# A change to a kernel

A Trainium2 kernel in raw Bass. Each change is traced through the code before it is run; then its result is given, and at the end why.

## The inputs

From the reference program:

~~~python
D_MODEL = 1024
BATCH = 1
SEQ = 256
DEPTH = 2
HEAD_DIM = 64
CONV_CH = 512
CONV_K = 3
FOX_HEADS = 8
FOX_WIDTH = FOX_HEADS * HEAD_DIM
EVEN_IN = 3 * CONV_CH + 3 * FOX_WIDTH + FOX_HEADS
Q_BLOCK = 128
NSA_GROUPS = 4
NSA_HPG = 4
NSA_HEADS = NSA_GROUPS * NSA_HPG
NSA_WIDTH = NSA_HEADS * HEAD_DIM
NSA_KV = NSA_GROUPS * HEAD_DIM
CMP_LEN = 32
CMP_STRIDE = 16
SLC_LEN = 64
SLC_TOPN = 16
WINDOW = 512
SLC_QCHUNK = 16
ODD_IN = NSA_WIDTH + 6 * NSA_KV + 3 * NSA_HEADS
REL_BUCKETS = 32
REL_MAX_DIST = 128
PEER_HEADS = 8
PEER_NKEYS = 128
PEER_EXPERTS = PEER_NKEYS * PEER_NKEYS
PEER_QDIM = 128
PEER_TOPK = 16
PEER_CHUNK = 128
N_EVEN = (DEPTH + 1) // 2
N_ODD = DEPTH // 2
EPS = 1e-6
NEG_INF = -1e30
FORCE_SCORE = 1e6
N_HEADS = D_MODEL // HEAD_DIM
SWA_Q_HEADS = N_HEADS // 2
SWA_KV_HEADS = max(1, SWA_Q_HEADS // 4)
MOBA_HEADS = N_HEADS - SWA_Q_HEADS
SWA_WIDTH = SWA_Q_HEADS * HEAD_DIM
SWA_KV_WIDTH = SWA_KV_HEADS * HEAD_DIM
MOBA_WIDTH = MOBA_HEADS * HEAD_DIM
def setup_inputs(seed=0):
    out = dict(first_inputs(seed))
    for name, value in second_inputs(seed + 1).items():
        if name != "x":
            out[name + "_2"] = value
    return out
def setup_inputs(seed=0):
    import zlib
    import numpy as np
    out = dict(_drawn_inputs(seed))
    spreads = {}
    factors = {'ada_b': 3.166,
     'even_q_g': 8.0,
     'even_k_g': 8.0,
     'odd_b_gate': 48.79,
     'odd_q_g': 8.0,
     'odd_k_g': 8.0,
     'odd_cmp_pos': 4.393,
     'ada_b_2': 2.764,
     'mix_b_in_2': 5.7,
     'attn_sinks_2': 4.736,
     'group_gain_2': 8.207,
     'rel_table': 4.234}
    for name, (base, spread) in spreads.items():
        noise = np.random.default_rng([zlib.crc32(name.encode()), seed]).standard_normal(out[name].shape)
        drawn = base * np.exp(spread * noise) if base else spread * noise
        out[name] = jnp.asarray(drawn.astype(out[name].dtype))
    for name, factor in factors.items():
        out[name] = (out[name] * factor).astype(out[name].dtype)
    return out
~~~

## The kernel

This version passes the check below. Parts that the changes do not touch are left out, as marked.

~~~python
import math
from contextlib import ExitStack
import numpy as np
import concourse.bass as bass
from concourse import mybir
F32 = mybir.dt.float32
F32R = mybir.dt.float32r
U32 = mybir.dt.uint32
ALU = mybir.AluOpType
ACT = mybir.ActivationFunctionType
AX = mybir.AxisListType
P = 128
S = 256
TT = S // P
D = 1024
KD = D // P
HD = 64
SCALE = HD ** -0.5
EPS = 1e-6
BIG = 1e30
FMAX = 3.0e38
UNIT = 1024
SLOTS = 4
FF = 2816
NF = FF // P
NE = 128
PH = 8
TOPK = 16
NCMP = 15
CMP_LEN = 32
GB = 4
# ... lines 32 to 39 stand in the diff
FIRST = 2 * KD
EARLY = 6 * KD
HYB_BANK = (1, 2, 4, 5, 6, 7, 1, 2)
ADA_FFN = EARLY + 96
NVEC = 30
TW = 384
_COLS = [("ident", P), ("ones", P), ("bd", P), ("iota", P), ("cmask", TW), ("rowmask", 1),
         ("adab", NVEC * KD), ("norm", 4 * KD), ("pre", 6 * KD), ("post", 6 * KD),
         ("convw", 12), ("bf", 1), ("fqg", 1), ("fkg", 1), ("nqg", 1), ("nkg", 3),
         ("pos", 2 * CMP_LEN), ("w2", 2 * P), ("keys", 2 * NE), ("bgate", 48),
         ("mixb", 2 * 13), ("gain", 2 * KD), ("sinks", 2 * 8)]
COL = {}
_at = 0
for _n, _w in _COLS:
    COL[_n] = (_at, _w)
    _at += _w
NPAR = _at
TAB = {"rel": (0, 16), "rel2": (16, 16), "hot": (32, 512), "mask": (544, 512), "mask2": (1056, 512)}
NTAB = 1568
MIX0_FILL = [(1,), (2,), (3, 4), (5,), (6, 7), (8,), (9, 10), (11,), ()]
MIX0_BANK = (0, 1, 6, 7)
MIX0_UNITS = 1 + 24 + 8
MIX1_UNITS = 15 + 6 + 8 + 8
MIX1_FILL = {0: (0,), 1: (1,), 2: (2,), 3: (3,), 4: (4,), 5: (5, 6), 6: (7,), 7: (8,), 8: (9,), 9: (10,), 10: (14, 11),
             11: (12, 15, 20), 12: (13, 21), 13: (22,), 14: (16, 23), 15: (24, 30), 16: (25,), 17: (26,), 18: (27,), 19: (31,)}
MIX1_COMPRESS = (4, 6, 8, 9, 10, 11, 12, 13)
MIX1_BLOCKS = [(1, 0), (1, 1), (2, 0), (2, 1), (0, 0), (0, 1), (1, 2), (2, 2), (0, 2), (1, 3), (2, 3), (0, 3)]
PIECE0 = 22
PEER_UNITS = 8 + 2 * NE
FFN_UNITS = 3 * NF
HYB_UNITS = 2 + 16 + 8
HYB_SPLIT = 12 + 8
PHASES = ["mix0", "peer0", "mix1", "peer1", "ffn0", "hyb0", "ffn1", "ffn2", "hyb1", "ffn3"]
_SIZE = {"mix0": MIX0_UNITS, "mix1": MIX1_UNITS, "peer": PEER_UNITS, "ffn": FFN_UNITS, "hyb": HYB_UNITS}
def phase_units(name):
    return _SIZE[name] if name in _SIZE else _SIZE[name[:-1]]
def program(nc, xT, par, tab, vrow, cond, ada, stream, outT, upto=None):
    phases = PHASES[:upto]
    start = {}
    units = 0
    for ph in phases:
        start[ph] = units
        units += phase_units(ph)
    att0 = {"mix0": 0, "mix1": 8, "hyb0": 8 + 48, "hyb1": 8 + 48 + 16}
    pair0 = {"mix0": 1, "mix1": 5, "hyb0": 13, "hyb1": 21}
    bias0 = {"hyb0": 0, "hyb1": 4}
    hn0 = {"mix0": 0, "mix1": 8}
    split0, nsplit = {}, 0
    for ph in PHASES:
# ... lines 89 to 101 left out
    with ExitStack() as ctx:
# ... lines 103 to 113 left out
        ps = [ctx.enter_context(nc.psum_tensor(f"ps{i}", [P, 512], F32)) for i in range(8)]
# ... lines 115 to 122 left out
        arena = sb("arena", [P, NE, S])
# ... lines 124 to 126 left out
        flat = arena[:].rearrange("p a b -> p (a b)")
# ... lines 128 to 199 left out
        hparts = over("hidden_parts", "arena", [P, 2, NF, S], sum_at)
# ... lines 201 to 218 left out
        gel = [ps[6 + k][:, 0:S] for k in range(2)]
# ... lines 220 to 227 left out
        og = over("gained_outputs", "arena", [P, 2, KD, S], og_at)
        ahi = over("expert_high", "pick", [P, 2, S])
# ... lines 230 to 282 left out
        o_read = sem("o_read")
        bias_in = [sem(f"bias_in{e}") for e in range(2)]
        kv_out = sem("kv_out")
        kv_raw = sem("kv_raw")
        blk_ready = sem("blk_ready")
        cmp_h = sem("cmp_h")
        cmp_mm = sem("cmp_mm")
        cmp_vc = sem("cmp_vc")
        y_part = sem("y_part")
        y_taken = sem("y_taken")
        gate_z = sem("gate_z")
        gate_s = sem("gate_s")
        gate_ready = sem("gate_ready")
        og_ready = sem("og_ready")
        og_low = sem("og_low")
        osq_ready = sem("osq_ready")
        og_sum = sem("og_sum")
        og_std = sem("og_std")
        y_mixed = sem("y_mixed")
        h_free = sem("h_free")
        y_bank = sem("y_bank")
        pq_ready = sem("pq_ready")
        ps_ready = sem("ps_ready")
        ps_read = sem("ps_read")
        gelu_ready = sem("gelu_ready")
        rexp_in = sem("rexp_in")
        rexp_out = sem("rexp_out")
        route_ready = sem("route_ready")
        routeT_ready = sem("routeT_ready")
        routeT_read = sem("routeT_read")
        column_ready = sem("column_ready")
        gates_split = sem("gates_split")
        ones_ready = sem("ones_ready")
        unit_mult = sem("unit_mult")
        x_saved = sem("x_saved")
        x_back = sem("x_back")
        hot_ready = sem("hot_ready")
        hot2_ready = sem("hot2_ready")
        g_ready = sem("g_ready")
        g_read = sem("g_read")
        out_done = sem("out_done")
        xhi_ready = sem("xhi_ready")
        xlo_ready = sem("xlo_ready")
        whi_ready = sem("whi_ready")
        wlo_ready = sem("wlo_ready")
        ahi_ready = sem("ahi_ready")
        alo_ready = sem("alo_ready")
        hhi_ready = sem("hhi_ready")
        hlo_ready = sem("hlo_ready")
# ... lines 332 to 337 stand in the diff
        def cmp_cols(tt):
            o = (1 - tt) * P + CMP_LEN - 1
            return slice(o, o + 16 * (NCMP - 1) + 1, 16)
        def full_cols(tt):
            return slice(0, P) if tt == 0 else slice(P, TW)
        mix1_insts = [dict(kind=kind, i=i, half=half, f=f, chunk=2 * i + half)
                      for kind, i in MIX1_BLOCKS for half in range(2) for f in range(2)]
        def slot_of(unit):
            return ring[:, unit % SLOTS, :].rearrange("p (k n) -> p k n", k=KD)
        def wait_unit(pe, unit, it=0, per=0):
            pe.wait_ge(loaded[unit % SLOTS], it * (per // SLOTS * 16) + 16 * (unit // SLOTS + 1))
        def parts_of(unit, n):
            return whi[:, n % 2, :], wlo[:, unit % SLOTS, :]
        def wait_used(eng, unit, it=0, per=0):
            eng.wait_ge(unit_done, it * per + unit + 1)
        def wait_alone(eng, semaphore, value):
            eng.wait_ge(semaphore, value)
            eng.sem_inc(passed, 1)
        block = ctx.enter_context(nc.Block())
        @block.sync
        def _(sp):
            sp.dma_start(cond_early, cond[0:1, 0:D].to_broadcast([P, D])).then_inc(c_in, 16)
            for k in range(FIRST // 2):
                sp.dma_start(ada_start[:, 2 * k:2 * k + 2, :],
                             ada[2 * k:2 * k + 2].rearrange("u p n -> p u n")).then_inc(ada_first[k], 16)
                if k == 1:
                    sp.dma_start(x[:], xT).then_inc(params_in, 16)
                if k == 3:
                    sp.dma_start(prm[:], par).then_inc(params_in, 16)
                    sp.dma_start(tabs[0:32, :], tab).then_inc(params_in, 16)
            for u in range(SLOTS):
                sp.dma_start(ring[:, u], stream[u]).then_inc(loaded[u], 16)
            rounds = units // SLOTS
            with sp.Fori(1, rounds) as i:
                for s in range(SLOTS):
                    sp.wait_ge(unit_done, i * SLOTS + (s - SLOTS + 1))
                    sp.dma_start(ring[:, s], stream[i * SLOTS + s]).then_inc(loaded[s], 16)
            for u in range(rounds * SLOTS, units):
                sp.wait_ge(unit_done, u - SLOTS + 1)
                sp.dma_start(ring[:, u % SLOTS], stream[u]).then_inc(loaded[u % SLOTS], 16)
            sp.wait_ge(x_ready, KD * len(phases))
            sp.dma_start(outT, x[:]).then_inc(out_done, 16)
            sp.wait_ge(out_done, 16)
        @block.tensor
        def _(pe):
            def products(out, unit, rhs, it=0, per=0, m=P, h_from=None, freed=None):
                w = slot_of(unit)
                wait_unit(pe, unit, it, per)
                for kt in range(KD):
# ... lines 387 to 512 left out
            def spread_t(unit, n, a, it, per, first, last):
                hi, lo = parts_of(unit, n)
                pe.wait_ge(whi_ready, it * per + (n + 1))
                pe.wait_ge(ahi_ready, it * per + (a + 1))
                for tt in range(TT):
                    toks = slice(tt * P, (tt + 1) * P)
                    for c, (act_part, w) in enumerate(((ahi, hi), (ahi, lo), (alo, hi))):
# ... lines 520 to 836 left out
            def peer(ph, l, u):
# ... lines 838 to 841 left out
                query(0)
                for hd in range(PH):
                    if hd + 1 < PH:
                        query(hd + 1)
                    pe.wait_ge(pq_ready, PH * l + hd + 1)
                    if hd >= 2:
                        pe.wait_ge(ps_read, PH * l + hd - 1)
                    for tt in range(TT):
                        for half in range(2):
                            rows_ = slice(half * HD, half * HD + HD)
                            mm = pe.matmul(ps[2 + 2 * (hd % 2) + half][:, tt * P:(tt + 1) * P],
                                           pq[rows_, hd % 2, tt * P:(tt + 1) * P], keys[rows_, :],
                                           start=True, stop=True)
                    mm.then_inc(ps_ready, 1)
                u += PH
                n = split0[ph] - NPLAIN
                for e in range(NPLAIN):
                    pe.wait_ge(gelu_ready, NE * l + e + 1)
                    products(ps[e % 2][:, 0:S], u + e, h, freed=h_free if e == NPLAIN - 1 else None)
                def expert(k, it=0, per=0):
                    pe.wait_ge(gelu_ready, it * per + (NE * l + k + 1))
                    products_split(ps[k % 2][:, 0:S], u + k, n + k, xhi, xlo, it, per)
                def expert_first(k):
                    out = ps[k % 2][:, 0:S]
                    hi, lo = (w.rearrange("p (k n) -> p k n", k=KD) for w in parts_of(u + k, n + k))
                    pe.wait_ge(gelu_ready, NE * l + k + 1)
                    pe.wait_ge(xhi_ready, xhi0[ph] + 4)
                    pe.wait_ge(wlo_ready, n + k + 1)
                    for kt in range(KD):
                        pe.matmul(out, hi[:, kt, :], xhi[:, kt, :], start=(kt == 0), stop=False)
                        pe.matmul(out, lo[:, kt, :], xhi[:, kt, :], start=False, stop=False)
                    for kt in range(KD):
                        if kt % 2 == 0:
                            pe.wait_ge(xlo_ready, xlo0[ph] + kt // 2 + 1)
                        mm = pe.matmul(out, hi[:, kt, :], xlo[:, kt, :], start=False, stop=(kt == KD - 1))
                    mm.then_inc(unit_done, 1)
                def gate(g, it=0, per=0):
                    pe.wait_ge(hot_ready, it * per + (S // 4 * l + g + 3))
                    pe.wait_ge(hot2_ready, it * per + (S // 4 * l + g + 1))
                    pe.wait_ge(g_read, it * per + (S // 4 * l + g + 3))
                    for t in range(4):
                        out = ps[4 + g % 2][:, t * NE:(t + 1) * NE]
                        pe.matmul(out, hot[:, g % 2, 2, t, :], hot[:, g % 2, 0, t, :], start=True, stop=False)
                        mm = pe.matmul(out, hot[:, g % 2, 2, t, :], hot[:, g % 2, 1, t, :], start=False, stop=True)
                    mm.then_inc(g_ready, 1)
                expert_first(NPLAIN)
                for k in range(NPLAIN + 1, NPLAIN + 4):
                    expert(k)
                with pe.Fori(0, (DIRECT - NPLAIN) // 4 - 1) as i:
# ... lines 891 to 897 stand in the diff
                                mm = pe.transpose(out[:, tt * P:(tt + 1) * P], r_out[:, tt, w, :], ident)
                        mm.then_inc(routeT_ready, 1)
                    expert(k)
                with pe.Fori(0, SINGLE // 4) as i:
                    for e in range(4):
                        expert(DIRECT + BEFORE + e, i, 4)
# ... lines 904 to 910 stand in the diff
                for k in range(4):
                    spread_t(u + k, n + k, a + k, 0, 0, k == 0, False)
                with pe.Fori(0, NE // 4 - 2) as i:
                    for k in range(4, 8):
                        spread_t(u + k, n + k, a + k, i, 4, False, False)
                for k in range(NE - 4, NE):
                    spread_t(u + k, n + k, a + k, 0, 0, False, k == NE - 1)
                for b in range(2):
                    pe.wait_ge(y_act, 2 * l + b + 1)
                    pe.wait_ge(y_dve, 2 * l + b + 1)
                    for k in range(4 * b, 4 * b + 4):
                        for tt in range(TT):
                            c0 = (k % 2) * S + tt * P
                            mm = pe.transpose(ps[k // 2][:, c0:c0 + P], ysb[:, tt, k * P:(k + 1) * P], ident)
                        if k % 2:
                            mm.then_inc(y_turned, 1)
            pe.wait_ge(params_in, 48)
            for ph in phases:
                after_normed = norm_no[ph] > 4
                if after_normed:
                    busy(4)
                    pe.wait_ge(std_ready, norm_no[ph])
                    busy(13)
                if ph != "peer1":
                    sum_squares(norm_no[ph], 2 if after_normed else 0)
                if ph != "mix0":
                    busy(13, ps[3] if after_normed else ps[4])
                if ph == "mix0":
                    pe.wait_ge(tab_ready, 1)
                    for a, name in enumerate(("rel", "rel2")):
                        c0, w = TAB[name]
                        h0 = TAB["hot"][0]
                        mm = pe.matmul(ps[2 + a][0:16, :], tabs[0:32, c0:c0 + w], tabs[0:32, h0:h0 + 512],
                                       start=True, stop=True)
                    mm.then_inc(tab_read, 1)
                u = start[ph]
                if ph == "mix0":
                    mix0(u)
                elif ph == "mix1":
                    mix1(u)
                elif ph.startswith("peer"):
                    peer(ph, int(ph[-1]), u)
                elif ph.startswith("ffn"):
                    ffn(ph, int(ph[-1]), u)
                else:
                    hyb(ph, int(ph[-1]), u)
                if norm_no[ph] >= 4:
                    sum_pairs(norm_no[ph] + 1)
        @block.scalar
        def _(act):
            def high(unit, n, it=0, per=0):
                hi, _ = parts_of(unit, n)
                wait_unit(act, unit, it, per)
                nc.scalar.copy(hi, ring[:, unit % SLOTS, :]).then_inc(whi_ready, 1)
# ... lines 965 to 967 left out
            def norm_in(no, ph):
# ... lines 969 to 979 left out
                elif ph.startswith("peer"):
                    have(ACT.Gelu_apprx_tanh)
# ... lines 982 to 1026 left out
            def turned(g, k, inst):
                act.wait_ge(t_ready, g + k + 1)
                if inst["kind"] == "cmp":
                    c = nc.scalar.copy(pt[0:NCMP, k % 2, 0:S], ps[6 + k % 2][0:NCMP, 0:S])
                else:
                    c = nc.scalar.copy(pt[:, k % 2, :], ps[6 + k % 2][:, 0:TW])
# ... lines 1033 to 1041 left out
            def mix0(u):
# ... lines 1043 to 1052 left out
                def values(r):
                    wait_used(act, u + r)
                    nc.scalar.copy(v_sb[:, 2 * r:2 * r + 2, :],
# ... lines 1056 to 1063 left out
                def conv(r):
# ... lines 1065 to 1067 left out
                    nc.scalar.copy(ccs, ps[(3 * r) % 2][:, 0:S]).then_inc(conv_c, 1)
# ... lines 1069 to 1079 left out
            def mix1(u):
# ... lines 1081 to 1087 left out
                for n in range(2):
                    wait_used(act, u + 8 + n)
                    nc.scalar.copy(v_sb[:, 2 * n:2 * n + 2, :],
# ... lines 1091 to 1103 left out
                def turned1(k):
                    act.wait_ge(t_ready, g + k + 1)
                    if mix1_insts[k]["kind"] == 0:
                        c = nc.scalar.copy(pt[0:NCMP, k % 2, 0:S], ps[4 + k % 3][0:NCMP, 0:S])
                    else:
                        c = nc.scalar.copy(pt[:, k % 2, :], ps[4 + k % 3][:, 0:TW])
                    c.then_inc(pt_ready, 1)
                def filled(j):
                    if j < 4:
                        wait_used(act, u + j)
                        nc.scalar.copy(kcv[:, j, :], ps[2 + j % 2][:, 0:S]).then_inc(kv_raw, 1)
                    elif j in (5, 7):
                        wait_used(act, u + j)
                        nc.scalar.copy(v_sb[:, j - 1:j + 1, :],
                                       ps[2 + j // 7][:, 0:S].rearrange("p (a b) -> p a b", a=2)).then_inc(kv_out, 1)
                    elif j in (9, 13):
                        wait_used(act, u + j)
                        nc.scalar.activation(chid[:, j // 13, 0:2 * NCMP], ps[7][:, 0:2 * NCMP],
                                             ACT.Gelu_apprx_tanh).then_inc(cmp_h, 1)
# ... lines 1123 to 1131 left out
                    elif j == 16:
                        act.wait_ge(cmp_mm, 2)
                        nc.scalar.copy(vc_sb[0:NCMP, :, :], ps[3][0:NCMP, 0:2 * P].rearrange("p (a b) -> p a b", a=2)).then_inc(cmp_vc, 1)
                    elif j in (23, 27):
# ... lines 1136 to 1138 left out
                        nc.scalar.copy(qs_all[:, 4 + 2 * p:6 + 2 * p, :], raw)
# ... lines 1140 to 1155 left out
            def hyb(ph, l, u):
                n = split0[ph]
                act.drain()
                for q in range(4):
                    nc.scalar.copy(xparts[:, 0, 2 * q:2 * q + 2, :], hT[:, 2 * q:2 * q + 2, :]).then_inc(xhi_ready, 1)
                high(u + 3, n)
                wait_used(act, u + 1)
                nc.scalar.copy(v_sb[:, 2:4, :], ps[2][:, 0:S].rearrange("p (a b) -> p a b", a=2)).then_inc(v_ready, 1)
                wait_used(act, u + 2)
                nc.scalar.copy(v_sb[:, 0:2, :], ps[0][:, 0:S].rearrange("p (a b) -> p a b", a=2)).then_inc(v_ready, 1)
# ... lines 1166 to 1176 left out
                for i in range(4):
# ... lines 1178 to 1193 left out
                    if i < 3:
                        wait_used(act, b + 3)
                        e = 4 * ((i + 1) % 2)
                        nc.scalar.copy(v_sb[:, e:e + 2, :], ps[0][:, 0:S].rearrange("p (a b) -> p a b", a=2)).then_inc(v_ready, 1)
# ... lines 1198 to 1208 left out
                for j in range(2, KD):
                    if j == 4:
                        act.wait_ge(og_sum, l + 1)
                        nc.scalar.activation(conv_t[:, :, :], ps[0][:].rearrange("p (a b) -> p a b", a=2), ACT.Sqrt, bias=eps,
                                             scale=1.0 / 512).then_inc(og_std, 1)
                    wait_used(act, u + j - 2)
                    high(u + j, n + j)
            def ffn(ph, no, u):
                n = split0[ph]
                if no == 0:
                    act.wait_ge(c_late_in, 16 * 3)
                    nc.scalar.activation(cond_ffn, cond_ffn, ACT.Silu).then_inc(c_ready, 1)
                with act.Fori(0, NF // 2) as i:
                    for e in range(2):
                        g, k = u + 2 * e, n + 2 * e
                        wait_used(act, g, i, 4)
                        high(g + 2, k + 2, i, 4)
                        nc.scalar.activation(sl[:, e, :], ps[2 * e][:, 0:S], ACT.Silu).then_inc(silu_ready, 1)
                        wait_used(act, g + 1, i, 4)
                        high(g + 3, k + 3, i, 4)
                        act.wait_ge(ffn_h, i * 2 + (NF * no + e + 3))
                        nc.scalar.copy(hparts[:, 0, i * 2 + e, :], hid[:, e, :]).then_inc(hhi_ready, 1)
                u, n = u + 2 * NF, n + 2 * NF
                with act.Fori(0, 5) as i:
                    for e in range(4):
                        wait_used(act, u + e, i, 4)
                        high(u + e + 2, n + e + 2, i, 4)
            def peer(ph, l, u):
                for hd in range(PH):
                    wait_used(act, u + hd)
                    if hd >= 2:
                        act.wait_ge(ps_ready, PH * l + hd - 1)
                    nc.scalar.copy(pq[:, hd % 2, :], ps[hd % 2][:, 0:S]).then_inc(pq_ready, 1)
                    act.wait_ge(ps_ready, PH * l + hd + 1)
                    for half in range(2):
                        c = nc.scalar.copy(score[:, :, 2 * hd + half, :],
                                           ps[2 + 2 * (hd % 2) + half][:, 0:S].rearrange("p (t n) -> p t n", t=TT))
                    c.then_inc(ps_read, 1)
                u += PH
                n = split0[ph] - NPLAIN
                act.wait_ge(x_saved, 16 * (l + 1))
                for q in range(4):
                    nc.scalar.copy(xhi[:, 2 * q:2 * q + 2, :], hT[:, 2 * q:2 * q + 2, :]).then_inc(xhi_ready, 1)
                def gelu(j):
                    wait_used(act, u + j)
                    if j >= NPLAIN - 2:
                        high(u + j + 2, n + j + 2)
                    nc.scalar.activation(arena[:, j, :], ps[j % 2][:, 0:S], ACT.Gelu_apprx_tanh).then_inc(gelu_ready, 1)
                def gelu_aside(j, it=0, per=0):
# ... lines 1258 to 1264 stand in the diff
                    for t in range(4):
                        nc.scalar.activation(hot[:, g % 2, 2, t, :], iota, ACT.Square, bias=oT4[:, 0, it + g // 4, g % 4, t:t + 1])
                    act.drain()
                    nc.scalar.activation(hot[:, g % 2, 2, :, :], hot_sq[:, g % 2, 2, :, :], ACT.Relu, bias=1.0,
                                         scale=-1.0).then_inc(hot2_ready, 1)
                for j in range(DIRECT):
                    gelu(j)
                    if j in EXP_AFTER:
                        tt = EXP_AFTER.index(j)
                        act.wait_ge(rexp_in, TT * l + tt + 1)
                        nc.scalar.activation(r_out[:, tt, 2, :], r_cv[:].rearrange("p g k -> p (g k)"), ACT.Exp).then_inc(rexp_out, 1)
# ... lines 1276 to 1302 stand in the diff
                    high(u + e + 2, n + e + 2)
                act.wait_ge(c_late_in, 16 * (l + 1))
                nc.scalar.activation(cond_late, cond_late, ACT.Silu).then_inc(c_ready, 1)
                with act.Fori(1, NE // 4 - 1) as i:
                    for e in range(4):
                        wait_used(act, u + e, i, 4)
                        activations_high(i * 4 + (e + 2), e % 2)
                        high(u + e + 2, n + e + 2, i, 4)
                for k in range(NE - 4, NE - 2):
                    wait_used(act, u + k)
                    activations_high(k + 2, k % 2)
                    high(u + k + 2, n + k + 2)
                nxt = next_ffn(ph)
                if nxt:
                    wait_used(act, u + NE - 2)
                    high(start[nxt], split0[nxt])
                wait_used(act, u + NE - 1)
                for b in range(2):
                    nc.scalar.copy(ysb[:, 0, b * 512:(b + 1) * 512], ps[4 + b][:]).then_inc(y_act, 1)
                if nxt:
                    high(start[nxt] + 1, split0[nxt] + 1)
            act.wait_ge(setup_done, 1)
            act.wait_ge(c_in, 16)
            nc.scalar.activation(cond_early, cond_early, ACT.Silu).then_inc(c_ready, 1)
            act.wait_ge(params_in, 48)
            for ph in phases:
                norm_in(norm_no[ph], ph)
                if ph == "mix0":
                    act.wait_ge(ada_read, 2)
                shift(ph, vec_of(ph))
                u = start[ph]
                if ph == "mix0":
                    mix0(u)
                elif ph == "mix1":
                    mix1(u)
                elif ph.startswith("peer"):
                    peer(ph, int(ph[-1]), u)
                elif ph.startswith("ffn"):
                    ffn(ph, int(ph[-1]), u)
                else:
                    hyb(ph, int(ph[-1]), u)
                if norm_no[ph] >= 4:
                    norm_out(norm_no[ph] + 1, ph, u + phase_units(ph) - 1)
        @block.vector
        def _(dve):
            V = nc.vector
            def low(unit, n, it=0, per=0):
                hi, lo = parts_of(unit, n)
                dve.wait_ge(whi_ready, it * per + (n + 1))
                V.tensor_tensor(out=lo, in0=ring[:, unit % SLOTS, :], in1=hi, op=ALU.subtract).then_inc(wlo_ready, 1)
# ... lines 1353 to 1370 left out
            def norm_in(ph, vec, gain):
                V.scalar_tensor_tensor(out=acol[:], in0=mods[:, vec + 1, :], scalar=1.0, in1=gain, op0=ALU.add, op1=ALU.mult)
                if ph.startswith("ffn"):
                    if ph == "ffn0":
                        low(start[ph], split0[ph])
                    low(start[ph] + 1, split0[ph] + 1)
# ... lines 1377 to 1400 left out
            def add_normed(ph, vec, post, factor):
                V.scalar_tensor_tensor(out=acol[:], in0=mods[:, vec + 2, :], scalar=factor, in1=post, op0=ALU.mult, op1=ALU.mult)
                nxt = next_ffn(ph)
                if nxt and ph.startswith("ffn"):
                    low(start[nxt], split0[nxt])
# ... lines 1406 to 1444 left out
            def normalize(g, k, inst):
# ... lines 1446 to 1452 left out
                for tt in range(TT):
# ... lines 1454 to 1457 left out
                    gate = inst["gate"][:, tt:tt + 1] if "gate" in inst else None
                    m = V.tensor_scalar(prob[:, b, cols], prob[:, b, cols], rinv[:, b, tt:tt + 1], gate, ALU.mult,
                                        ALU.bypass if gate is None else ALU.mult)
# ... lines 1461 to 1556 left out
            def mix1(u, vec):
# ... lines 1558 to 1592 left out
                def normalize1(k):
# ... lines 1594 to 1597 left out
                    for tt in range(TT):
                        cols = slice(tt * NCMP, (tt + 1) * NCMP) if inst["kind"] == 0 else full_cols(tt)
                        gate = g6[:, tt, inst["half"], inst["f"], inst["i"], inst["kind"]:inst["kind"] + 1]
                        m = V.tensor_scalar(prob3[b][:, cols], prob3[b][:, cols], rinv3[:, b, tt:tt + 1], gate, ALU.mult, ALU.mult)
# ... lines 1602 to 1636 left out
            def hyb(ph, l, u):
# ... lines 1638 to 1646 left out
                low(u + 3, n)
                wait_used(dve, u)
                project(ks[:, 1], ps[1], bcol[:, 4:5], 1.0)
                low(u + 4, n + 1)
                wait_used(dve, u + 3)
                project(qs[:, 0], ps[3], bcol[:, 0:1], -SCALE)
                low(u + 5, n + 2)
# ... lines 1654 to 1662 left out
                for i in range(4):
# ... lines 1664 to 1674 left out
                    low(b + 2, m + 2)
# ... lines 1676 to 1688 left out
                    low(b + 4 if i < 3 else b + 3, m + 3)
                    for k in range(2):
                        normalize(g, k, causal[k])
                    if i < 3:
                        low(b + 5, m + 4)
# ... lines 1694 to 1697 left out
                low(u + 2, n + 2)
                low(u + 3, n + 3)
# ... lines 1700 to 1703 left out
                low(u + 4, n + 4)
                lows = n
                for n in range(KD):
# ... lines 1707 to 1712 left out
                    if n < 3:
                        low(u + n + 5, lows + n + 5)
                    if n == 6 and next_ffn(ph):
                        low(start[next_ffn(ph)], split0[next_ffn(ph)])
                dve.drain()
            def ffn(ph, no, u):
                n = split0[ph]
                m = ADA_FFN + 32 * no
                for f in range(NF):
                    e = f % 2
                    g, k = u + 2 * f, n + 2 * f
                    low(g + 2, k + 2)
# ... lines 1725 to 1733 left out
                    low(g + 3, k + 3)
# ... lines 1735 to 1738 left out
                for f in range(NF - 2):
                    low(u + f + 2, n + f + 2)
# ... lines 1741 to 1743 left out
            def peer(ph, l, u):
# ... lines 1745 to 1747 left out
                def step():
# ... lines 1749 to 1753 left out
                    if steps[0] >= PLAIN_STEPS:
                        low(u + lows[0], n + lows[0])
# ... lines 1756 to 1809 left out
                    sv4 = r_sv.rearrange("p (h w) k -> p h w k", w=2)
                    for h in groups(PH, 3):
                        V.tensor_tensor(out=cand[:, h], in0=sv4[:, h, 0, :].unsqueeze(2).to_broadcast([P, TOPK, TOPK]),
                                        in1=sv4[:, h, 1, :].unsqueeze(1).to_broadcast([P, TOPK, TOPK]), op=ALU.add)
                    dve.drain()
                    cf = sc.rearrange("p g n -> p (g n)").rearrange("p (h c) -> p h c", h=PH)
                    for h in groups(PH, 3):
                        V.max(r_cv[:, h, 0:8], cf[:, h, :])
                    dve.drain()
                    for h in groups(PH, 3):
                        V.max_index(r_ci[:, h, 0:8], r_cv[:, h, 0:8], cf[:, h, :])
                    dve.drain()
                    for h in groups(PH, 3):
                        V.match_replace(cf[:, h, :], r_cv[:, h, 0:8], cf[:, h, :], -FMAX)
                    dve.drain()
                    for h in groups(PH, 3):
                        V.max(r_cv[:, h, 8:16], cf[:, h, :])
                    dve.drain()
                    for h in groups(PH, 3):
                        V.max_index(r_ci[:, h, 8:16], r_cv[:, h, 8:16], cf[:, h, :])
                    dve.drain()
                    cif = r_ci[:].rearrange("p h k -> p (h k)")
                    V.tensor_scalar(r_ab[:, 0, :], cif, 4, None, ALU.logical_shift_right)
                    V.tensor_scalar(r_ab[:, 1, :], cif, 15, None, ALU.bitwise_and)
                    V.tensor_copy(r_sum, r_cv[:, :, 0])
                    dve.drain()
                    V.tensor_copy(r_abf, r_ab[:])
                    V.tensor_tensor(out=r_cv, in0=r_cv, in1=r_sum.unsqueeze(2).to_broadcast([P, PH, TOPK]),
                                    op=ALU.subtract).then_inc(rexp_in, 1)
                    dve.drain()
                    assert tt == 0 or EXP_AFTER[tt] - 2 <= lows[0] <= EXP_AFTER[tt] + 3, (tt, lows[0])
                    si4 = r_sif.rearrange("p (h w) k -> p h w k", w=2)
                    for w in range(2):
                        for c in range(0, PH, 2):
                            k0 = c * TOPK
                            V.tensor_tensor(out=eq, in0=r_abf[:, w, k0:k0 + 2 * TOPK].unsqueeze(2).to_broadcast([P, 2 * TOPK, TOPK]),
                                            in1=iota[:, 0:TOPK].unsqueeze(1).to_broadcast([P, 2 * TOPK, TOPK]), op=ALU.is_equal)
                            dve.drain()
                            step()
                            for h in range(2):
                                part = eq[:, h * TOPK:(h + 1) * TOPK, :]
                                V.tensor_tensor(out=part, in0=part,
                                                in1=si4[:, c + h, w, :].unsqueeze(1).to_broadcast([P, TOPK, TOPK]), op=ALU.mult)
                            dve.drain()
                            V.tensor_reduce(r_out[:, tt, w, k0:k0 + 2 * TOPK], eq, AX.X, ALU.add)
                            dve.drain()
                            step()
                gates(1)
                while lows[0] < DIRECT + 2:
# ... lines 1859 to 1865 stand in the diff
                    a = arena[:].rearrange("p j (c b t) -> p j c b t", b=GB, t=4)[:, :, it + g // GB, g % GB, :]
                    V.tensor_tensor(out=a, in0=ps[4 + g % 2][:].rearrange("p (t j) -> p j t", t=4), in1=a,
                                    op=ALU.mult).then_inc(g_read, 1)
                def columns_hot(g, it=0, per=0):
                    dve.wait_ge(hot_ready, it * per + (S // 4 * l + g + 1))
                    V.tensor_tensor(out=hot_j[:, g % 2], in0=iota.unsqueeze(1).to_broadcast([P, 4, NE]),
                                    in1=route_j.rearrange("p (c b t) -> p c b t", b=GB, t=4)[:, it + g // GB, g % GB, :]
                                    .unsqueeze(2).to_broadcast([P, 4, NE]), op=ALU.is_equal).then_inc(column_ready, 1)
                dve.wait_ge(ones_ready, l + 1)
# ... lines 1875 to 1887 stand in the diff
                dve.drain()
                with dve.Fori(0, SINGLE // 4) as i:
                    for e in range(4):
                        weigh(e, i, 4)
                        low(u + DIRECT + BEFORE + e + 2, n + DIRECT + BEFORE + e + 2, i, 4)
                        columns_hot(e + 2, i, 4)
# ... lines 1894 to 1916 stand in the diff
                        activations_low(e + 2, a + e + 2)
                        low(u + e + 2, n + e + 2)
                    if e >= 8 and e % 5 in (0, 2):
                        if m == EARLY + 48 * l:
                            dve.wait_ge(c_ready, 2 + l)
                        ada_next(m, cond_late)
                        m += 1
                assert m == EARLY + 48 * (l + 1)
                wait_used(dve, u + NE - 1)
                for b in range(2):
                    V.tensor_copy(ysb[:, 1, b * 512:(b + 1) * 512], ps[6 + b][:]).then_inc(y_dve, 1)
            V.memset(eps, EPS)
            V.memset(small[:, 4:5], 0.0).then_inc(neg_ready, 2)
            V.memset(small[:, 5:6], 0.0).then_inc(ffn_h, 2)
            V.memset(small[:, 6:7], 0.0).then_inc(gelu_ready, 2)
            V.memset(small[:, 7:8], 0.0).then_inc(g_read, GB)
            V.memset(small[:, 3:4], 0.0).then_inc(hot_ready, 2)
            dve.sem_inc(unit_mult, 2)
            for semaphore in (hn_std, o_read):
                dve.sem_inc(semaphore, 1)
            dve.sem_inc(g_ready, 2)
            V.memset(small[:, 24:25], 0.0).then_inc(setup_done, 1)
            dve.wait_ge(c_ready, 1)
            for k in range(KD):
                ada_unit(0, k, k, cond_early)
            dve.wait_ge(params_in, 48)
            ada_take(0, 0)
            h0 = TAB["hot"][0]
            V.tensor_scalar(tabs[0:32, h0:h0 + 512], tabs[0:32, h0:h0 + 512], -1.0, None, ALU.mult).then_inc(tab_ready, 1)
            for k in range(KD):
                ada_unit(1, k, KD + k, cond_early)
                if k == 3:
                    dve.wait_ge(std_ready, 1)
                    V.reciprocal(stat[:, 1], stat[:, 0])
            ada_take(1, 1)
            dve.drain()
            for ph in phases:
                vec = vec_of(ph)
                if norm_no[ph] < 4:
                    gain = pc("norm", KD * norm_no[ph], KD)
                else:
                    gain = pc("pre", KD * ((norm_no[ph] - 4) // 2), KD)
                norm_in(ph, vec, gain)
                u = start[ph]
                if ph == "mix0":
                    mix0(u)
                elif ph == "mix1":
                    mix1(u, vec)
                elif ph.startswith("peer"):
# ... lines 1966 to 1976 left out
        def _(pool):
            G = nc.gpsimd
            def low(unit, n):
                hi, lo = parts_of(unit, n)
                pool.wait_ge(whi_ready, n + 1)
                G.tensor_tensor(out=lo, in0=ring[:, unit % SLOTS, :], in1=hi, op=ALU.subtract).then_inc(wlo_ready, 1)
# ... lines 1983 to 2034 left out
            def peer(ph, l):
                pool.wait_ge(x_ready, KD * phases.index(ph))
                pool.dma_start(x_home, x[:]).then_inc(x_saved, 16)
                for k in range(NPLAIN, NPLAIN + POOL_LOWS):
                    low(start[ph] + PH + k, split0[ph] + k - NPLAIN)
                G.memset(arena[:, DIRECT:NE, :], 1.0).then_inc(ones_ready, 1)
# ... lines 2041 to 2057 left out
                pool.wait_ge(g_read, S // 4 * (l + 1) + GB)
# ... lines 2059 to 2224 left out
~~~

## The check

Each version is built for the chip and then run in the instruction-level simulator with its race detector on. The run must end, and the outputs must be finite and agree with the reference within bounds. A version can fail by a data race, a semaphore race, a deadlock, NaN or inf, wrong values, a read of memory that it has not written, or a refusal by the build. The simulator fills memory that was never written with NaN and refuses most reads of bytes that still belong to an earlier tile. The race detector takes semaphore waits and drains, with what follows from them, as order. Queue order serves between TensorE's matmuls and transposes, except in the row-tile case below; on another engine it does not order a compute instruction's write after an earlier compute instruction's read, whatever the distance. It also counts as data races, when nothing orders them, two engines on one PSUM bank and 32-partition quadrant, reads included; two matmuls from different row tiles of one tiling mode into one bank and quadrant; and two Pool instructions in which different Q7 cores both read or both write the same 16 partitions, the cores being counted from each operand's start partition. A wait on an engine's compute instruction covers its earlier compute instructions. Most reads of SBUF or PSUM bytes last written under another tensor's name are refused, padding included.

## Change 1, to the kernel above

~~~diff
--- before.py
+++ after.py
@@ -32,8 +32,9 @@
 NPLAIN = 4
 POOL_LOWS = 28
 DIRECT = 56
-BEFORE = 8
+BEFORE = 6
 SINGLE = 60
+TAIL = 2
 NORM_STEP = 9
 PLAIN_STEPS = 62
 EXP_AFTER = (12, 41)
@@ -332,6 +333,8 @@
         y_act = sem("y_act")
         y_dve = sem("y_dve")
         y_turned = sem("y_turned")
+        def gel_of(j):
+            return gel[j % 2] if j < NE - TAIL else ps[2 + j % 2][:, 0:S]
         def next_ffn(ph):
             i = phases.index(ph) + 1
             return phases[i] if i < len(phases) and phases[i].startswith("ffn") else None
@@ -891,7 +894,7 @@
                     for e in range(4):
                         expert(NPLAIN + 4 + e, i, 4)
                 for k in range(DIRECT, DIRECT + BEFORE):
-                    if k == DIRECT + 4:
+                    if k == DIRECT + 2:
                         for tt in range(TT):
                             pe.wait_ge(route_ready, TT * l + tt + 1)
                             for w, out in enumerate((ps[4][:, 0:S], route_j, route_g)):
@@ -904,7 +907,8 @@
                         gate(e, i, 4)
                 for e in range(NE - DIRECT - BEFORE - SINGLE):
                     expert(DIRECT + BEFORE + SINGLE + e)
-                    gate(SINGLE + e)
+                    if SINGLE + e < S // 4:
+                        gate(SINGLE + e)
                 u += NE
                 n += NE
                 a = NE * l
@@ -1258,7 +1262,7 @@
                     wait_used(act, u + j, it, per)
                     high(u + j + 2, n + j + 2, it, per)
                     act.wait_ge(unit_mult, it * per + ((NE - DIRECT) * l + j - DIRECT + 1))
-                    nc.scalar.activation(gel[j % 2], ps[j % 2][:, 0:S], ACT.Gelu_apprx_tanh).then_inc(gelu_ready, 1)
+                    nc.scalar.activation(gel_of(j), ps[j % 2][:, 0:S], ACT.Gelu_apprx_tanh).then_inc(gelu_ready, 1)
                 oT4 = r_outT[:].rearrange("p w (c b t) -> p w c b t", b=GB, t=4)
                 def rows_hot(g, it=0, per=0):
                     act.wait_ge(g_ready, it * per + (S // 4 * l + g + 1))
@@ -1276,27 +1280,30 @@
                         have(ACT.Gelu_apprx_tanh)
                 for j in range(DIRECT, DIRECT + BEFORE):
                     gelu_aside(j)
-                    if j == DIRECT + 4:
+                    if j == DIRECT + 2:
                         act.wait_ge(routeT_read, l + 1)
                         rows_hot(0)
-                    if j == DIRECT + 5:
+                    if j == DIRECT + 3:
                         rows_hot(1)
                 with act.Fori(0, SINGLE // 4) as i:
                     for e in range(4):
                         gelu_aside(DIRECT + BEFORE + e, i, 4)
                         rows_hot(e + 2, i, 4)
+                def activations_high(j, slot):
+                    nc.scalar.copy(ahi[:, slot, :], arena[:, j, :]).then_inc(ahi_ready, 1)
                 for e in range(NE - DIRECT - BEFORE - SINGLE):
-                    gelu_aside(DIRECT + BEFORE + SINGLE + e)
+                    j = DIRECT + BEFORE + SINGLE + e
+                    if j == NE - TAIL:
+                        act.wait_ge(g_read, S // 4 * (l + 1) + GB)
+                    if j == NE - 1:
+                        for k in range(2):
+                            activations_high(k, k)
+                    gelu_aside(j)
                     if SINGLE + e + 2 < S // 4:
                         rows_hot(SINGLE + e + 2)
                 u += NE
                 n += NE
-                def activations_high(j, slot):
-                    nc.scalar.copy(ahi[:, slot, :], arena[:, j, :]).then_inc(ahi_ready, 1)
-                act.wait_ge(g_read, S // 4 * (l + 1) + GB)
                 act.wait_ge(unit_mult, (NE - DIRECT) * (l + 1) + 2)
-                for k in range(2):
-                    activations_high(k, k)
                 for e in range(4):
                     wait_used(act, u + e)
                     activations_high(e + 2, e % 2)
@@ -1859,7 +1866,7 @@
                     step()
                 def unit_times(j, it=0, per=0):
                     dve.wait_ge(gelu_ready, it * per + (NE * l + j + 3))
-                    V.tensor_tensor(out=arena[:, it * per + j, :], in0=gel[j % 2], in1=arena[:, it * per + j, :],
+                    V.tensor_tensor(out=arena[:, it * per + j, :], in0=gel_of(j), in1=arena[:, it * per + j, :],
                                     op=ALU.mult).then_inc(unit_mult, 1)
                 def weigh(g, it=0, per=0):
                     dve.wait_ge(g_ready, it * per + (S // 4 * l + g + 3))
@@ -1875,13 +1882,13 @@
                 for j in range(DIRECT, DIRECT + BEFORE):
                     low(u + j + 2, n + j + 2)
                     unit_times(j)
-                    if j == DIRECT + 2:
+                    if j == DIRECT:
                         dve.wait_ge(routeT_ready, l + 1)
                         V.tensor_scalar(r_outT[:, 0, :], ps[4][:, 0:S], -1.0, None, ALU.mult)
                         V.tensor_copy(gate_hi[:], route_g)
                         dve.drain()
                         V.tensor_copy(small[:, 61:62], r_outT[:, 0, 0:1]).then_inc(routeT_read, 1)
-                    if j == DIRECT + 3:
+                    if j == DIRECT + 1:
                         V.tensor_tensor(out=gate_lo[:], in0=route_g, in1=gate_h, op=ALU.subtract).then_inc(gates_split, 1)
                         for g in range(2):
                             columns_hot(g)
@@ -1894,23 +1901,28 @@
                         dve.drain()
                         unit_times(DIRECT + BEFORE + e, i, 4)
                         dve.drain()
-                for e in range(NE - DIRECT - BEFORE - SINGLE):
-                    weigh(SINGLE + e)
-                    low(u + DIRECT + BEFORE + SINGLE + e + 2, n + DIRECT + BEFORE + SINGLE + e + 2)
-                    if SINGLE + e + 2 < S // 4:
-                        columns_hot(SINGLE + e + 2)
-                    dve.drain()
-                    unit_times(DIRECT + BEFORE + SINGLE + e)
-                    dve.drain()
-                u += NE
-                n += NE
                 a = NE * l
                 def activations_low(j, k, it=0, per=0):
                     dve.wait_ge(ahi_ready, it * per + (k + 1))
                     V.tensor_tensor(out=alo[:, k % 2, :], in0=arena[:, j, :], in1=ahi[:, k % 2, :],
                                     op=ALU.subtract).then_inc(alo_ready, 1)
-                for k in range(2):
-                    activations_low(k, a + k)
+                for e in range(NE - DIRECT - BEFORE - SINGLE):
+                    j = DIRECT + BEFORE + SINGLE + e
+                    if SINGLE + e < S // 4:
+                        weigh(SINGLE + e)
+                    if j == NE - 1:
+                        for k in range(2):
+                            activations_low(k, a + k)
+                    else:
+                        low(u + j + 2, n + j + 2)
+                    if SINGLE + e + 2 < S // 4:
+                        columns_hot(SINGLE + e + 2)
+                    dve.drain()
+                    unit_times(j)
+                    dve.drain()
+                u += NE
+                n += NE
+                low(u + 1, n + 1)
                 m = EARLY + 48 * l
                 for e in range(NE):
                     if e + 2 < NE:
~~~

### Trace

1. The hunks.
- `BEFORE` 8→6, new `TAIL = 2`. The loop covers experts 62..121 (was 64..123). The tail `NE - DIRECT - BEFORE - SINGLE` has 6 trips, j = 122..127.
- `gel_of(j)`: `gel[j % 2]` (ps[6], ps[7]) for j < 126; ps[2] for 126, ps[3] for 127.
- PE: the route transposes move from k = 60 to k = 58; tail gates only for g = 60..63.
- ACT: `gelu_aside` writes `gel_of(j)`; `rows_hot(0)`, `(1)` move to j = 58, 59. The `g_read` wait moves before j = 126, `activations_high(0)`, `(1)` before `gelu_aside(127)`.
- DVE: `unit_times` reads `gel_of(j)`; the route copies move to j = 56, 57. At j = 127 `activations_low(0)`, `(1)` replace the `low`, which follows the tail.

2. Counts for l = 0. `gelu_ready`, `unit_mult`, `g_ready` and `hot_ready` start at 2, `g_read` at GB = 4. `expert(k)` waits for `gelu_ready >= k + 1`, which is gelu(k-2). `gelu_aside(j)` waits for `unit_mult >= j - 55`, which is `unit_times(j-2)`. `unit_times(j)` waits for j + 3, which is gelu(j). The number of gates is 60 + 4 = 64 = S // 4, as is the number of `weigh` calls. `rows_hot` and `columns_hot` run 2 + 60 + 2 = 64 times. `low` covers units u+58..63, u+64..123, u+124..128, then u+129 after the loop, in ascending order. No count is short or doubled.

3. Parity in the loops. The loop base is 62 and each trip adds 4, an even step, so `ps[k % 2]`, `gel[j % 2]` and `whi[:, n % 2]` agree on each trip. Ring slots are `unit % SLOTS` with a step of 4 per trip, so the static slot holds. `wait_unit` adds `it * 16` to `16 * (unit // 4 + 1)`, which is right for any base. `gel_of` in the loop sees j = 62..65, all below 126.

4. Can the earlier routing deadlock? DVE runs `low(u+58)`, `unit_times(56)`, then waits for `routeT_ready`. PE issues the transposes before `expert(58)`, after `expert(57)` and `route_ready`. `expert(57)` needs gelu(55) and the low part of u+57, which the loop `while lows[0] < DIRECT + 2` issues before j = 56. `low(u+58)` needs `high(u+58)`, issued in `gelu_aside(56)` after unit 56 is done. All three offsets moved by exactly 2, and no cycle forms. ACT waits for `routeT_read` after gelu(58), which needs `expert(58)`, hence gelu(56) and low(58), both already issued.

5. Gate lag. Trip g now pairs `gate(g)` with `expert(62+g)`. `weigh(g)` multiplies all 128 arena rows for four tokens. It depends on `ones_ready`, and DVE drains separate it from `unit_times`. The product commutes, so the pairing does not change the values. `gate(0)` needs `rows_hot(0)`, issued at j = 58, and the Pool's `hot_ready`. `rows_hot(g+2)` waits for `gate(g)`, which follows `expert(62+g)`, as before with another base.

6. Tail order on ACT and DVE.
- j = 126: ACT waits for `g_read >= 68`, that is 4 + 64, so for `weigh(63)`, issued at DVE's j = 125 before `low(u+127)`. `weigh(63)` needs `gate(63)`, after `expert(125)`, which needs gelu(123) and low(125). These come earlier.
- `expert(126)` needs gelu(124) and low(126). `expert(127)` needs gelu(125) and low(127), whose high part comes from `gelu_aside(125)`.
- DVE at j = 127 waits for `ahi_ready`; ACT issues those copies right after `gelu_aside(126)`, with no further wait.
- `low(u+129)` needs `high(u+129)` from `gelu_aside(127)`, which waits for unit 127 and for the load of u+129.
No deadlock appears.

7. `activations_high(0)`, `(1)` read arena rows 0 and 1. Their last writer is `weigh(63)`, covered by the `g_read` wait. They write `ahi`, laid `over("expert_high", "pick", ...)`. Which other names share "pick" is left out. If `hot` does, its readers are the gates, and `g_read >= 68` follows `gate(63)` through `g_ready`. ACT's own `rows_hot(63)` precedes `gate(63)` through `hot2_ready`. The dropped cover is `unit_mult`, which concerns only `gel` and arena rows 56 upward. `activations_low` reads rows 0 and 1 after a drain and the `ahi_ready` wait.

8. Why the tail leaves ps[6] and ps[7]. The results are read from `ps[4 + b]` by ACT and `ps[6 + b]` by DVE, so `spread_t` accumulates in banks 4..7. `spread_t(0)` waits for `whi_ready >= n + 1` and `ahi_ready >= a + 1`. It can now start before `unit_times(127)`. Is every access to banks 4..7 finished by then?
- Banks 4 and 5: the last reader is `weigh(63)`, before `ahi_ready` through `g_read`.
- Bank 6: the last use is j = 124, written by gelu(124) and read by `unit_times(124)`. `whi_ready >= n + 1` is `high(u+128)`, which stands before the `unit_mult` wait in `gelu_aside(126)`. `activations_high(0)` comes after that wait (`unit_mult >= 71`, `unit_times(124)`), so `ahi_ready` closes bank 6.
- Bank 7: the last use is j = 125, read by `unit_times(125)`. ACT waits for it (`unit_mult >= 72`) only inside `gelu_aside(127)`, after both `activations_high` calls and after `high(u+129)`.

9. Is `unit_times(125)` ordered before `spread_t(0)` writes bank 7? `ahi_ready >= a + 1` carries `g_read >= 68` and `unit_mult >= 71`. `weigh(63)` precedes `unit_times(125)` on DVE and does not cover it. `expert(127)` carries low(127), also earlier than `unit_times(125)`. What remains are the waits for `lo` and `alo` in the omitted lines of `spread_t`. `wlo_ready >= n + 1` is `low(u+128)`, issued at j = 126, after `unit_times(125)` and a drain. The printed loop runs `(ahi, hi), (ahi, lo), (alo, hi)` inside `for tt`, and the only waits at the top are for the high parts. So the low waits stand inside the loop, and at tt = 0 they must be passed before the `lo` and `alo` matmuls. ACT copies banks 4, 5 into `ysb[:, 0]` and DVE copies banks 6, 7 into `ysb[:, 1]`. Hence tt = 0 writes banks 4, 5 and tt = 1 writes banks 6, 7. The tt = 1 matmuls follow the tt = 0 waits for `low(u+128)` and `activations_low(0)`, both later than `unit_times(125)` on DVE. A wait on an engine's compute instruction covers its earlier compute instructions, so bank 7 closes.

10. ps[2] and ps[3]. gelu(126) and gelu(127) write them as fp32 from ScalarE, which the Trainium skill, "PSUM — Partial Sum Buffer", allows. `unit_times` has one PSUM input. The definitions of `route_j` and `route_g` are left out. If they lie in these banks, their last reader is `columns_hot(63)` at j = 123, or the Pool-side gate copies earlier. `g_read >= 68` comes from `weigh(63)`, later on DVE, and ACT passes it before gelu(126). The later PE transposes into `ps[k // 2]` wait for `y_dve`, issued after `unit_times(127)`.

11. `high(u+129)` overwrites `whi` slot (n+127) % 2 after unit 127 is done, and that unit needed low(127). `activations_high(2)` overwrites `ahi` slot 0 after `wait_used(act, u)`, and `spread_t(0)` needed `activations_low(0)`. The retained `unit_mult >= 74` wait still covers rows 56..127. For l = 1 the offsets 128, 72 and 64 equal the per-layer increments.

12. Weighing. No deadlock, count error or illegal operand was found. The riskiest new access is `spread_t(0)` writing ps[7] against `unit_times(125)`. It is closed by `low(u + j + 2, n + j + 2)` at j = 126, which TensorE must wait for during tt = 0. The bank placement of the route tensors and the aliases of "pick" are unprinted and leave some risk. The version is expected to pass.

Verdict before the run: it passes the check (chance of passing: 77 in 100).

### Result

The version passed the check. It also gave the right result on a Trainium2 chip.

## Why change 1 passed

A near version failed with a data race:

~~~text
PsumBankConflict: PSUM bank conflict (core 0): Activation WRITE(ps2) and the earlier DVE READ(ps2) both use PSUM bank 2, partitions 0-31, and nothing orders them: the earlier instruction is DVE instruction #889 and engine Activation is only synchronized with DVE instructions through #887.
Prior Instruction I-12316 : DVE TensorTensor wait:S[gelu_ready]>=129 out=[dt.float32@arena_set+32256:[[32768, 128], [1, 256]]] in=[dt.float32@ps2_set:[[512, 128], [1, 256]], dt.float32@arena_set+32256:[[32768, 128], [1, 256]]] op=AluOpType.mult  update:S[unit_mult]++1
[cut]
~~~

From that version to this one:

~~~diff
--- before.py
+++ after.py
@@ -335,5 +335,5 @@
         y_turned = sem("y_turned")
         def gel_of(j):
-            return gel[j % 2] if j < NE - TAIL else ps[2][:, j % 2 * S:(j % 2 + 1) * S]
+            return gel[j % 2] if j < NE - TAIL else ps[2 + j % 2][:, 0:S]
         def next_ffn(ph):
             i = phases.index(ph) + 1
~~~

The weakest place is the new `gel_of`, which moves the last two activations out of ps[6] and ps[7] so that `spread_t` may start early. `gelu_aside(j)` waits for `unit_mult >= (NE - DIRECT) * l + j - DIRECT + 1`. With `dve.sem_inc(unit_mult, 2)`, the value 72 at j = 127 covers `unit_times(125)` only. So gelu(127) on ScalarE may overlap `unit_times(126)` on VectorE. The line `ps[2 + j % 2][:, 0:S]` makes that harmless: j = 126 uses ps[2], j = 127 uses ps[3].

The near version had `ps[2][:, j % 2 * S:(j % 2 + 1) * S]`, two column halves of one bank. The message's prior instruction I-12316 waits for `gelu_ready>=129` (126 + 3) and writes arena offset 32256 = 126 × 256, so it is `unit_times(126)` for l = 0. The Activation instruction's own line is cut from the message, but the repair moves only the buffer of j = 127 (j = 126 stays in `ps[2][:, 0:S]`) and then passes, so that write is gelu(127).

The deciding rule comes from the Trainium skill, "PSUM — Partial Sum Buffer": two engines on one bank and quadrant collide even at disjoint columns. The check states it too, and the message agrees. The kernel before the change has the same two-deep wait, protected there by `gel = [ps[6 + k][:, 0:S] for k in range(2)]`, one bank per parity.

The trace in hindsight. One clause is false: step 10 calls the gate copies that read `route_g` Pool-side, but the printed ones, `V.tensor_copy(gate_hi[:], route_g)` and the `V.tensor_tensor` into `gate_lo`, run on VectorE, and GpSimd cannot read PSUM at all. Its conclusion stands, since both come before `weigh(63)` on VectorE. Steps 8 and 9 decided it, closing banks 4 to 7 against the early `spread_t`. Step 10 checked ps[2] and ps[3] against earlier and later users but never tested gelu(127) against `unit_times(126)`, the overlap that the separate banks make safe; step 1 only recorded the banks. Step 9 inferred the `wlo_ready` and `alo_ready` waits and the bank per `tt` from left-out lines of `spread_t`. Step 7 rested on the unprinted aliases of "pick", step 10 on the unprinted `route_j` and `route_g`. The race detector's pass settles those three doubts for the check; the chip run gave the right result.

To carry over. When a double-buffered PSUM tile that one engine writes and another reads is moved, and the writer waits only for the read two steps back, check that the two buffers lie in different banks (or quadrants); different columns of one bank still collide.
